# Re-staging the per-head mLSTM work (key and value transposes, gate weights, activation table preload) across the six projection tiles on ScalarE, VectorE and TensorE

A Trainium2 kernel in raw Bass, reviewed for correctness before it was run.

## The reference

~~~python
import math
import jax, jax.numpy as jnp
from jax import lax
import numpy as np
D_MODEL = 2048
BATCH = 1
SEQ = 256
DEPTH = 2
DEC_BATCH = 8
DEC_SEQ = 8
PAST_LEN = 2048
PAGE_SIZE = 128
M_HEADS = 8
M_DQK = D_MODEL // (2 * M_HEADS)
M_DV = D_MODEL // M_HEADS
M_CHUNK = 64
GATE_CAP = 15.0
H_DK = 128
H_HEADS = D_MODEL // H_DK
H_DV = D_MODEL // H_HEADS
H_FDIM = H_HEADS * H_DK
H_CHUNK = 32
FF_DIM = -(-8 * D_MODEL // (3 * 256)) * 256
N_MLSTM = (DEPTH + 1) // 2
N_HGRN = DEPTH // 2
M_IN = 2 * M_HEADS * M_DQK + 2 * M_HEADS * M_DV + 2 * M_HEADS
H_IN = 2 * H_FDIM + 2 * H_HEADS * H_DV
EPS = 1e-6
kernel_name = 'hybrid_mlstm_hgrn2_step'
def rms_norm(x, g):
    x32 = x.astype(jnp.float32)
    return x32 * lax.rsqrt(jnp.mean(x32 * x32, axis=-1, keepdims=True) + EPS) * g.astype(jnp.float32)
def to_chunks(a, L):
    B, T = a.shape[:2]
    return a.reshape(B, T // L, L, *a.shape[2:]).swapaxes(0, 1)
def from_chunks(a):
    NC, B, L = a.shape[:3]
    return a.swapaxes(0, 1).reshape(B, NC * L, *a.shape[3:])
def soft_cap(z):
    return GATE_CAP * jnp.tanh(z / GATE_CAP)
def mlstm_mixer(h, C0, n0, m0, w_in, b_gates, head_g, w_out):
    B, T, _ = h.shape
    proj = h @ w_in.astype(jnp.float32)
    s1 = M_HEADS * M_DQK
    s2 = M_HEADS * M_DV
    q, k, v, o, ig, fg = jnp.split(proj, [s1, 2 * s1, 2 * s1 + s2, 2 * s1 + 2 * s2, 2 * s1 + 2 * s2 + M_HEADS], axis=-1)
    q = q.reshape(B, T, M_HEADS, M_DQK)
    k = k.reshape(B, T, M_HEADS, M_DQK) * (M_DQK ** -0.5)
    v = v.reshape(B, T, M_HEADS, M_DV)
    b32 = b_gates.astype(jnp.float32)
    ig = soft_cap(ig + b32[:M_HEADS])
    lf = jax.nn.log_sigmoid(soft_cap(fg + b32[M_HEADS:]))
    L = math.gcd(T, M_CHUNK)
    causal = jnp.tril(jnp.ones((L, L), dtype=bool))
    def body(carry, xs):
        C, n, m = carry
        qc, kc, vc, igc, lfc = xs
        b = jnp.cumsum(lfc, axis=1)
        dlog = b[:, :, None, :] - b[:, None, :, :] + igc[:, None, :, :]
        dlog = jnp.where(causal[None, :, :, None], dlog, -jnp.inf)
        inter = b + m[:, None, :]
        m_t = jnp.maximum(inter, jnp.max(dlog, axis=2))
        w_intra = jnp.exp(dlog - m_t[:, :, None, :])
        w_inter = jnp.exp(inter - m_t)
        s = jnp.einsum('bthc,bjhc->btjh', qc, kc) * w_intra
        num = jnp.einsum('btjh,bjhv->bthv', s, vc) + w_inter[..., None] * jnp.einsum('bthc,bhcv->bthv', qc, C)
        den = jnp.sum(s, axis=2) + w_inter * jnp.einsum('bthc,bhc->bth', qc, n)
        hc = num / jnp.maximum(jnp.abs(den), jnp.exp(-m_t))[..., None]
        b_last = b[:, -1]
        g = b_last[:, None, :] - b + igc
        m_new = jnp.maximum(b_last + m, jnp.max(g, axis=1))
        w = jnp.exp(g - m_new[:, None, :])
        decay = jnp.exp(b_last + m - m_new)
        C_new = decay[..., None, None] * C + jnp.einsum('bjh,bjhc,bjhv->bhcv', w, kc, vc)
        n_new = decay[..., None] * n + jnp.einsum('bjh,bjhc->bhc', w, kc)
        return (C_new, n_new, m_new), hc
    carry0 = (C0.astype(jnp.float32), n0.astype(jnp.float32), m0.astype(jnp.float32))
    (C, n, m), hs = lax.scan(body, carry0, (to_chunks(q, L), to_chunks(k, L), to_chunks(v, L), to_chunks(ig, L), to_chunks(lf, L)))
    hs = rms_norm(from_chunks(hs), head_g.reshape(M_HEADS, M_DV))
    out = (hs.reshape(B, T, M_HEADS * M_DV) * jax.nn.sigmoid(o)) @ w_out.astype(jnp.float32)
    return out, C, n, m
def hgrn2_mixer(h, S0, lb, w_in, gn_g, w_out):
    B, T, _ = h.shape
    proj = h @ w_in.astype(jnp.float32)
    q, fpre, iv, g = jnp.split(proj, [H_FDIM, 2 * H_FDIM, 2 * H_FDIM + H_HEADS * H_DV], axis=-1)
    f = lb + (1.0 - lb) * jax.nn.sigmoid(fpre)
    lf = jnp.log(f).reshape(B, T, H_HEADS, H_DK)
    k = (1.0 - f).reshape(B, T, H_HEADS, H_DK)
    q = q.reshape(B, T, H_HEADS, H_DK) * (H_DK ** -0.5)
    iv = iv.reshape(B, T, H_HEADS, H_DV)
    L = math.gcd(T, H_CHUNK)
    causal = jnp.tril(jnp.ones((L, L), dtype=bool))
    def body(S, xs):
        qc, kc, lfc, ic = xs
        A = jnp.cumsum(lfc, axis=1)
        diff = jnp.where(causal[None, :, :, None, None], A[:, :, None] - A[:, None, :], -jnp.inf)
        wd = jnp.exp(diff)
        s = jnp.einsum('bthc,bjhc,btjhc->btjh', qc, kc, wd)
        oc = jnp.einsum('btjh,bjhv->bthv', s, ic) + jnp.einsum('bthc,bhcv->bthv', qc * jnp.exp(A), S)
        A_last = A[:, -1]
        S_new = jnp.exp(A_last)[..., None] * S + jnp.einsum('bjhc,bjhv->bhcv', kc * jnp.exp(A_last[:, None] - A), ic)
        return S_new, oc
    S, os_ = lax.scan(body, S0.astype(jnp.float32), (to_chunks(q, L), to_chunks(k, L), to_chunks(lf, L), to_chunks(iv, L)))
    o = rms_norm(from_chunks(os_), gn_g.reshape(H_HEADS, H_DV)).reshape(B, T, H_HEADS * H_DV)
    out = (o * jax.nn.silu(g)) @ w_out.astype(jnp.float32)
    return out, S
def swiglu_ffn(h, w_up, w_down):
    a, u = jnp.split(h @ w_up.astype(jnp.float32), 2, axis=-1)
    return (jax.nn.silu(a) * u) @ w_down.astype(jnp.float32)
def trunk(x, mC, mn, mm, hS, norm_mix_g, norm_ffn_g, norm_final_g, mlstm_w_in, mlstm_b_gates,
          mlstm_head_norm_g, mlstm_w_out, hgrn_w_in, hgrn_lower_bounds, hgrn_g_norm_g, hgrn_w_out,
          ffn_w_up, ffn_w_down):
    lb_all = jnp.cumsum(jax.nn.softmax(hgrn_lower_bounds.astype(jnp.float32), axis=0), axis=0)
    lb_all = lb_all - lb_all[0]
    Cs, ns, ms, Ss = [], [], [], []
    for i in range(DEPTH):
        h = rms_norm(x, norm_mix_g[i])
        j = i // 2
        if i % 2 == 0:
            out, C, n, m = mlstm_mixer(h, mC[j], mn[j], mm[j], mlstm_w_in[j], mlstm_b_gates[j],
                                       mlstm_head_norm_g[j], mlstm_w_out[j])
            Cs.append(C); ns.append(n); ms.append(m)
        else:
            out, S = hgrn2_mixer(h, hS[j], lb_all[i], hgrn_w_in[j], hgrn_g_norm_g[j], hgrn_w_out[j])
            Ss.append(S)
        x = x + out.astype(x.dtype)
        x = x + swiglu_ffn(rms_norm(x, norm_ffn_g[i]), ffn_w_up[i], ffn_w_down[i]).astype(x.dtype)
    y = rms_norm(x, norm_final_g).astype(x.dtype)
    return y, jnp.stack(Cs), jnp.stack(ns), jnp.stack(ms), jnp.stack(Ss)
def setup_inputs(seed: int = 0) -> dict:
    key = jax.random.key(seed)
    ks = jax.random.split(key, 24)
    nrm = jax.random.normal
    f32 = jnp.float32
    return {
        'x_prompt': nrm(ks[0], (BATCH, SEQ, D_MODEL), f32),
        'x_sample': nrm(ks[1], (DEC_BATCH, DEC_SEQ, D_MODEL), f32),
        'state_mlstm_C': 0.5 * nrm(ks[2], (N_MLSTM, DEC_BATCH, M_HEADS, M_DQK, M_DV), f32),
        'state_mlstm_n': jnp.abs(nrm(ks[3], (N_MLSTM, DEC_BATCH, M_HEADS, M_DQK), f32)),
        'state_mlstm_m': nrm(ks[4], (N_MLSTM, DEC_BATCH, M_HEADS), f32),
        'state_hgrn_S': 0.5 * nrm(ks[5], (N_HGRN, DEC_BATCH, H_HEADS, H_DK, H_DV), f32),
        'norm_mix_g': 1.0 + 0.02 * nrm(ks[6], (DEPTH, D_MODEL), f32),
        'norm_ffn_g': 1.0 + 0.02 * nrm(ks[7], (DEPTH, D_MODEL), f32),
        'norm_final_g': 1.0 + 0.02 * nrm(ks[8], (D_MODEL,), f32),
        'mlstm_w_in': nrm(ks[9], (N_MLSTM, D_MODEL, M_IN), f32) * D_MODEL ** -0.5,
        'mlstm_b_gates': jnp.concatenate([0.1 * nrm(ks[10], (N_MLSTM, M_HEADS), f32),
                                          3.0 + 3.0 * jax.random.uniform(ks[11], (N_MLSTM, M_HEADS), f32)], axis=-1),
        'mlstm_head_norm_g': 1.0 + 0.02 * nrm(ks[12], (N_MLSTM, M_HEADS * M_DV), f32),
        'mlstm_w_out': nrm(ks[13], (N_MLSTM, M_HEADS * M_DV, D_MODEL), f32) * (M_HEADS * M_DV) ** -0.5,
        'hgrn_w_in': nrm(ks[14], (N_HGRN, D_MODEL, H_IN), f32) * D_MODEL ** -0.5,
        'hgrn_lower_bounds': 0.1 * nrm(ks[15], (DEPTH, H_FDIM), f32),
        'hgrn_g_norm_g': 1.0 + 0.02 * nrm(ks[16], (N_HGRN, H_HEADS * H_DV), f32),
        'hgrn_w_out': nrm(ks[17], (N_HGRN, H_HEADS * H_DV, D_MODEL), f32) * (H_HEADS * H_DV) ** -0.5,
        'ffn_w_up': nrm(ks[18], (DEPTH, D_MODEL, 2 * FF_DIM), f32) * D_MODEL ** -0.5,
        'ffn_w_down': nrm(ks[19], (DEPTH, FF_DIM, D_MODEL), f32) * FF_DIM ** -0.5,
    }
def reference(x_prompt, x_sample, state_mlstm_C, state_mlstm_n, state_mlstm_m, state_hgrn_S,
              norm_mix_g, norm_ffn_g, norm_final_g, mlstm_w_in, mlstm_b_gates, mlstm_head_norm_g,
              mlstm_w_out, hgrn_w_in, hgrn_lower_bounds, hgrn_g_norm_g, hgrn_w_out, ffn_w_up, ffn_w_down):
    B = x_prompt.shape[0]
    zC = jnp.zeros((N_MLSTM, B, M_HEADS, M_DQK, M_DV), jnp.float32)
    zn = jnp.zeros((N_MLSTM, B, M_HEADS, M_DQK), jnp.float32)
    zm = jnp.zeros((N_MLSTM, B, M_HEADS), jnp.float32)
    zS = jnp.zeros((N_HGRN, B, H_HEADS, H_DK, H_DV), jnp.float32)
    y_prompt, C_p, n_p, m_p, S_p = trunk(
        x_prompt, zC, zn, zm, zS, norm_mix_g, norm_ffn_g, norm_final_g, mlstm_w_in, mlstm_b_gates,
        mlstm_head_norm_g, mlstm_w_out, hgrn_w_in, hgrn_lower_bounds, hgrn_g_norm_g, hgrn_w_out,
        ffn_w_up, ffn_w_down)
    y_sample, C_s, n_s, m_s, S_s = trunk(
        x_sample, state_mlstm_C, state_mlstm_n, state_mlstm_m, state_hgrn_S, norm_mix_g, norm_ffn_g,
        norm_final_g, mlstm_w_in, mlstm_b_gates, mlstm_head_norm_g, mlstm_w_out, hgrn_w_in,
        hgrn_lower_bounds, hgrn_g_norm_g, hgrn_w_out, ffn_w_up, ffn_w_down)
    return (y_prompt, y_sample, C_p, n_p, m_p, S_p, C_s, n_s, m_s, S_s)
_drawn_inputs = setup_inputs
def setup_inputs(seed=0):
    import zlib
    import numpy as np
    out = dict(_drawn_inputs(seed))
    spreads = {}
    factors = {'norm_final_g': 8.181,
     'mlstm_head_norm_g': 3.888,
     'hgrn_g_norm_g': 21.439,
     'norm_ffn_g': 2.93}
    for name, (base, spread) in spreads.items():
        noise = np.random.default_rng([zlib.crc32(name.encode()), seed]).standard_normal(out[name].shape)
        drawn = base * np.exp(spread * noise) if base else spread * noise
        out[name] = __import__('jax').numpy.asarray(drawn.astype(out[name].dtype))
    for name, factor in factors.items():
        out[name] = (out[name] * factor).astype(out[name].dtype)
    return out
~~~

## The kernel before

This version passed the check below.

Parts that the change does not touch are left out, as marked.

~~~python
from contextlib import ExitStack
import concourse.bass as bass
from concourse import mybir
P = 128
D = 2048
KT = D // P
TP = 256
NB, TB = 8, 8
TS = NB * TB
T = TP + TS
ROW_GROUPS = 4
TW = T + TS
MH, MDV = 8, 256
HH = 16
FF = 5632
GROUPS = ((0, 16), (16, 16), (32, 12))
EPS = 1e-6
CAP = 15.0
SEG = 64
LEVELS = (32, 16, 8, 4, 2, 1)
QK_SCALE = float(P) ** -0.5
FAR = 1e30
# ... lines 23 to 25 left out
ALU = mybir.AluOpType
ACT = mybir.ActivationFunctionType
EXP_LN_SET = "natural_log_exp_and_others"
# ... lines 29 to 61 left out
def trunk(nc, x_prompt, x_sample, C_in, n_in, m_in, S_in, norm_mix_g, norm_ffn_g, norm_final_g,
# ... lines 63 to 68 left out
    with ExitStack() as ctx:
        ctx.enter_context(nc.allow_non_contiguous_dma(reason="64 stabilisers and 16 biases, one word each"))
        def sb(name, shape, dt=F32):
            return ctx.enter_context(nc.sbuf_tensor(name, shape, dt))
        def sem(name):
            return ctx.enter_context(nc.semaphore(name))
# ... lines 75 to 103 left out
        GAIN_MIX, GAIN_FFN, GAIN_FINAL, GAIN_M, GAIN_H = (0, KT), (2 * KT, 3 * KT), 4 * KT, 5 * KT, 6 * KT
        ARENA = 9200
# ... lines 106 to 127 left out
        PICKED = 2 * TB
        NROWS = 2 * T + NB + TS
        R_DECAY, R_INTER, R_EM = T, T + NB, T + NB + TS
# ... lines 131 to 170 left out
        C = raw[:, 3, :].rearrange("p (b v) -> p b v", b=NB)
# ... lines 172 to 186 left out
        S = carve(NB, P)
# ... lines 188 to 199 left out
        bank = [ctx.enter_context(nc.psum_tensor(f"bank{i}", [P, 512], F32)) for i in range(8)]
        MX = bank[2:8]
        NEW_C, NEW_S = (0, 2, 3, 5), (0, 1, 2, 3)
# ... lines 203 to 206 left out
        X_PARTS = ((0, 4), (4, 10), (10, KT))
# ... lines 208 to 286 left out
        NORM_GAIN = (GAIN_MIX[0], GAIN_FFN[0], GAIN_MIX[1], GAIN_FFN[1], None)
# ... lines 288 to 317 left out
        def norm_act(act, r, evacuated):
            act.preload_act_table_set(EXP_LN_SET)
            need(act, evac_done, evacuated)
            act.wait_ge(sum_done, r + 1)
# ... lines 322 to 324 left out
        M_IN, M_OUT, H_IN, H_OUT = by_name["m_in"], by_name["m_out"], by_name["h_in"], by_name["h_out"]
# ... lines 326 to 458 left out
            pool.wait_ge(evac_done, H_IN.base + 1)
            pool.dma_start(S, S_src[0]).then_inc(S_landed, 16)
            def store_S(h):
                pool.wait_ge(g_S, h + 1)
                apart(pool)
                at = h
                pool.dma_start(S_dst[bass.ds(at, 1)], S).then_inc(S_stored, 16)
                pool.dma_start(S_prompt[0, 0, bass.ds(at, 1)], S_p).then_inc(S_stored, 16)
                pool.wait_ge(S_stored, 32 * (h + 1))
                apart(pool)
            with pool.Fori(0, HH - 1) as h:
                store_S(h)
                pool.dma_start(S, S_src[bass.ds(h + 1, 1)]).then_inc(S_landed, 16)
            store_S(HH - 1)
        @block.scalar
        def _(act):
            for row, v in ((0, norm_mix_g.rearrange("l (k p) -> (l k) p", p=P)),
                           (2 * KT, norm_ffn_g.rearrange("l (k p) -> (l k) p", p=P)),
                           (4 * KT, norm_final_g.rearrange("(k p) -> k p", p=P)),
                           (5 * KT, mlstm_head_norm_g.rearrange("l (k p) -> (l k) p", p=P)),
                           (6 * KT, hgrn_g_norm_g.rearrange("l (k p) -> (l k) p", p=P))):
                act.dma_start(vec_rows[row:row + v.shape[0], :], v).then_inc(gains_landed, 16)
            act.wait_ge(cols_kept, 1)
            for j in range(KT):
                x_tile_act(act, 0, j, j % 2)
                if j == 0:
                    act.wait_ge(wg_landed, 16)
                    act.wait_ge(wg_zero, 2)
                    wide = w_hi[:, 1, :].rearrange("p (k m) -> p k m", k=KT)
                    act.activation(wide[:, :, 0:MH], wg_raw[:, :, 0:MH], ACT.Copy)
                    act.activation(wide[:, :, 32:32 + MH], wg_raw[:, :, MH:], ACT.Copy).then_inc(wg_hi_ready, 1)
            act.wait_ge(consts_ready, 1)
            def gate_rows():
                act.wait_ge(gates_scaled, 1)
                for p0 in (0, 32):
                    act.activation(t_gate[p0:p0 + MH], z_gate[p0:p0 + MH], ACT.Tanh, scale=1.0 / CAP,
                                   bias=gate_bias[p0:p0 + MH, 1:2])
                act.drain()
                act.preload_act_table_set(EXP_LN_SET)
                act.activation(t_gate[32:32 + MH], t_gate[32:32 + MH], ACT.Exp, scale=-CAP)
                act.drain()
                act.activation(t_gate[32:32 + MH], t_gate[32:32 + MH], ACT.Ln, bias=ones[32:32 + MH, 0:1]).then_inc(gates_capped, 1)
                act.wait_ge(lb_diff, 1)
                act.activation(bound_cols[:, 0:2, :], bound_cols[:, 0:2, :], ACT.Exp).then_inc(lb_exp, 1)
                split_high(act, M_IN, 0, 2)
                act.wait_ge(gates_summed, 1)
                act.activation(rows8[:, R_EM:R_EM + T], row_m[0:MH], ACT.Exp, scale=-1.0)
                act.activation(row_w[0:MH], row_w[0:MH], ACT.Exp)
                act.activation(rows8[:, R_DECAY:R_EM], rows8[:, R_DECAY:R_EM], ACT.Exp).then_inc(gates_exp, 1)
                act.drain()
                act.activation(rows_main[0:MH], rows8[:, 0:R_EM], ACT.Copy)
                act.activation(rows_em[0:MH], rows8[:, R_EM:], ACT.Copy).then_inc(rows_hi, 1)
            def m2(h):
                act.wait_ge(m_turned, h + 1)
                need(act, m_C1, h)
                act.activation(k_tok, MX[2][:, 0:3 * P].rearrange("p (a b) -> p a b", a=3), ACT.Copy)
                act.activation(em, MX[1][:, 0:T], ACT.Copy)
                act.preload_act_table_set(EXP_LN_SET)
                act.wait_ge(m_expo, h + 1)
                act.activation(spread[:, :], MX[0][:, T:T + NB + TS], ACT.Copy).then_inc(m_kept, 1)
                act.activation(att, att, ACT.Exp, scale=-1.0).then_inc(m_weights, 1)
            def m4(h):
                act.wait_ge(m_vturned, h + 1)
                for i in range(2):
                    last = act.activation(v_tok[:, :, i * P:(i + 1) * P],
                                          MX[2 + i][:, 0:3 * P].rearrange("p (a b) -> p a b", a=3), ACT.Copy)
                last.then_inc(m_vkept, 1)
            def m6(h):
                act.wait_ge(m_old, h + 1)
                act.activation(old_tok, MX[5][:, 0:MDV], ACT.Copy).then_inc(m_old_kept, 1)
                act.wait_ge(m_num, h + 1)
                act.activation(den, MX[1][:, 0:T], ACT.Abs).then_inc(m_abs, 1)
                act.wait_ge(evac_done, M_IN.base + 6 * h + 6)
                act.activation(oT, oT, ACT.Sigmoid).then_inc(m_sig, 1)
                act.wait_ge(m_hs, h + 1)
                act.activation(vT[:, :, 0:T], hs, ACT.Square).then_inc(m_sq, 1)
            def m7(h):
                act.preload_act_table_set(EXP_LN_SET)
                act.wait_ge(m_sum, h + 1)
                act.activation(m_rs, MX[1][:, 0:T], ACT.Ln, scale=1.0 / MDV, bias=eps_col[:, :])
                act.drain()
                act.activation(m_rs, m_rs, ACT.Exp, scale=-0.5).then_inc(m_rstd, 1)
            def m_body(it, before):
                for s in range(6):
                    if not (s in (1, 2) and isinstance(it, int)):
                        split_high(act, M_IN, it, s)
                    if s == 0 and isinstance(it, int):
                        act.wait_ge(gates_done, 1)
                        split_high(act, M_IN, it, 1)
                        norm_act(act, 0, 0)
                        gate_rows()
                    if s == 0 and before is not None:
                        m6(before)
                    if s == 1 and before is not None:
                        m7(before)
                    if s == 2:
                        m2(it)
                    if s == 4:
                        m4(it)
            m_body(0, None)
            with act.Fori(1, MH) as it:
                m_body(it, it - 1)
            def keep_y(j, parity):
                act.wait_ge(y_turned, j + 1)
                apart(act)
                tile = MX[parity]
                at = j * P if isinstance(j, int) else act.snap(j * P)
                act.activation(y_tok[:, 0:2, bass.ds(at, P)], tile[:, 0:TP].rearrange("p (b c) -> p b c", b=2), ACT.Copy)
                act.activation(y_tok[0:TS, 2:3, bass.ds(at, P)],
                               tile[0:TS, TP:TP + P].rearrange("p (b c) -> p b c", b=1), ACT.Copy).then_inc(y_kept, 1)
            def x_phase(ph, r, boundary):
                for s in range(4):
                    if not (ph is H_OUT and s == 1):
                        split_high(act, ph, 0, s)
                    if ph is H_OUT and s == 0:
                        split_high(act, ph, 0, 1)
                    if s in boundary:
                        boundary[s]()
                    if s == 1 and ph is H_OUT:
                        act.wait_ge(S_stored, HH * 32)
                    if s and r is not None:
                        x_tile_act(act, r, s - 1, (s - 1) % 2)
                    if s > 1 and r == 4:
                        keep_y(s - 2, s % 2)
                with act.Fori(1, ph.iters) as it:
                    for s in range(4):
                        split_high(act, ph, it, s)
                        if r is not None:
                            x_tile_act(act, r, it * 4 + s - 1, (s - 1) % 2)
                        if r == 4:
                            keep_y(it * 4 + s - 2, s % 2)
            def ffn(layer, r_in, r_out):
                pairs = 0
                for g, (first, n) in enumerate(GROUPS):
                    up, down = by_name[f"up{layer}{g}"], by_name[f"down{layer}{g}"]
                    pairs = layer * (FF // P) + first
                    def gate_sigmoid(it, s):
                        pair = pairs + it * 2 + (s - 1) // 2
                        act.wait_ge(f_a, pair + 1)
                        act.activation(f_sig[:, (s - 1) // 2, :], fa[:, (s - 1) // 2, :], ACT.Sigmoid).then_inc(f_sig_done, 1)
                    for s in range(4):
                        split_high(act, up, 0, s)
                        if g == 0 and s == 0:
                            x_tile_act(act, r_in, KT - 1, (KT - 1) % 2)
                        if g == 0 and s == 1:
                            norm_act(act, r_in, up.base)
                        if s % 2:
                            gate_sigmoid(0, s)
                    with act.Fori(1, up.iters) as it:
                        for s in range(4):
                            split_high(act, up, it, s)
                            if s % 2:
                                gate_sigmoid(it, s)
                    x_phase(down, r_out if g == len(GROUPS) - 1 else None, {})
            x_phase(M_OUT, 1, {0: lambda: m6(MH - 1), 1: lambda: m7(MH - 1)})
# ... lines 614 to 626 left out
            def h3(h):
                act.preload_act_table_set(EXP_LN_SET)
                act.wait_ge(g_f, h + 1)
                act.activation(h_logf, hf, ACT.Ln).then_inc(g_logf, 1)
# ... lines 631 to 650 left out
            def h9(h):
                act.preload_act_table_set(EXP_LN_SET)
                act.wait_ge(g_sum, h + 1)
                act.activation(h_rs, MX[4][:, 0:T], ACT.Ln, scale=1.0 / P, bias=eps_col[:, :])
# ... lines 655 to 697 left out
            keep_y(KT - 1, (KT - 1) % 2)
            act.preload_act_table_set(EXP_LN_SET)
            act.wait_ge(sum_done, 5)
            for p0, cols in ((P, slice(0, 2)), (TS, slice(2, 3))):
# ... lines 702 to 711 left out
        def _(dve):
# ... lines 713 to 730 left out
            def gate_rows():
# ... lines 732 to 770 left out
                M = rows8[:, 0:T]
# ... lines 772 to 783 left out
                dve.tensor_tensor(rows8[:, R_DECAY:R_INTER], m0[:, :], M[:, TP + TB - 1:T:TB], ALU.subtract)
                dve.tensor_tensor(rows8[:, R_INTER:R_EM].rearrange("p (b t) -> p b t", b=NB),
                                  m0[:, :].rearrange("p (b a) -> p b a", a=1).to_broadcast((MH, NB, TB)), M_seq,
                                  ALU.subtract).then_inc(gates_summed, 1)
            def lower_bounds():
                dve.wait_ge(lb_exp, 1)
                dve.tensor_tensor(bounds[:, 1, :], bound_cols[:, 0, :], bound_cols[:, 1, :], ALU.add)
                dve.drain()
                dve.reciprocal(bounds[:, 1, :], bounds[:, 1, :])
                dve.drain()
                for l in range(2):
                    dve.tensor_tensor(bound_cols[:, 2 + l, :], bound_cols[:, l, :], bounds[:, 1, :], ALU.mult)
                dve.drain()
                dve.tensor_tensor(bounds[:, 0, :], bound_cols[:, 2, :], bound_cols[:, 3, :], ALU.add)
                dve.drain()
                dve.tensor_tensor(bounds[:, 0, :], bounds[:, 0, :], bound_cols[:, 2, :], ALU.subtract)
                dve.drain()
                dve.tensor_scalar(bounds[:, 1, :], bounds[:, 0, :], -1.0, 1.0, ALU.mult, ALU.add)
            def keep_gate_columns():
                dve.wait_ge(rows_turned, 1)
                turned = MX[1][:, 0:2 * 3 * MH].rearrange("p (w b h) -> p w b h", w=2, b=3)
                dve.tensor_copy(gate_cols[:, :, :, :], turned).then_inc(rows_kept, 1)
                dve.wait_ge(rows_hi, 1)
                for rows, cols in ((rows_main, slice(0, R_EM)), (rows_em, slice(R_EM, NROWS))):
                    last = dve.tensor_tensor(rows[32:32 + MH], rows8[:, cols], rows[0:MH].bitcast(F32), ALU.subtract)
                last.then_inc(rows_ready, 1)
                dve.drain()
                dve.memset(v_tok[:, 0:2, MDV:MDV + 1], 1.0)
                dve.memset(q_old, 0.0)
                dve.drain()
            def evac_scaled(out, b, scale=None, cols=slice(0, T)):
                src = bank[b][:, cols]
                if scale is None:
                    return dve.tensor_tensor(out, src, rstd[:, cols], ALU.mult)
                return dve.scalar_tensor_tensor(out, src, scale, rstd[:, cols], ALU.mult, ALU.mult)
            def evac_twice(out, b, scale=None):
                evac_scaled(out[:, 0:T], b, scale)
                return evac_scaled(out[:, T:TW], b, scale, slice(TP, T))
            def m_evac(h, s):
                dve.wait_ge(gemm_done, M_IN.base + 6 * h + s + 1)
                if s < 3:
                    out, scale = ((kT, QK_SCALE), (vT[:, 0, :], None), (vT[:, 1, :], None))[s]
                    evac_twice(out, s % 2, scale).then_inc(evac_done, 1)
                else:
                    evac_scaled((qT, oT[:, 0, :], oT[:, 1, :])[s - 3], s % 2).then_inc(evac_done, 1)
            def head_col(v, h):
                return v[:, bass.ds(h, 1)]
            def m1(h):
                need(dve, m_turned, h)
                dve.tensor_scalar(head_rows, ones[:, :], head_of_row[:, bass.ds(h, 1)], None, ALU.mult).then_inc(m_row, 1)
            def m2(h):
                dve.wait_ge(m_turned, h + 1)
                for out, src, blk in ((slice(0, TP), slice(0, TP), 0), (slice(TP, TP + P), slice(P, TP), 1),
                                      (slice(TP + P, TP + P + TS), slice(TP, T), 2)):
                    last = dve.scalar_tensor_tensor(att[:, out], MX[0][:, src], gate_cols[:, 0, blk, bass.ds(h, 1)],
                                                    penal[:, out], ALU.subtract, ALU.max)
                last.then_inc(m_expo, 1)
                dve.wait_ge(m_kept, h + 1)
                for blk in range(3):
                    last = dve.tensor_scalar(wk[:, blk, :], k_tok[:, blk, :], gate_cols[:, 1, blk, bass.ds(h, 1)], None, ALU.mult)
                last.then_inc(m_wk, 1)
            def m4(h):
                dve.drain()
                dve.tensor_tensor(qw, qT[:, TP:T], spread[:, NB:], ALU.mult)
                dve.tensor_tensor(one_by_one(q_old), by_group(qT[:, TP:T]), by_group(spread[:, NB:]), ALU.mult)
                dve.drain()
                dve.tensor_tensor(qn.rearrange("p (b t) -> p b t", b=NB), qw.rearrange("p (b t) -> p b t", b=NB),
                                  n_cols[:, :, bass.ds(h, 1)].to_broadcast((P, NB, TB)), ALU.mult).then_inc(m_qw, 1)
            def m5(h):
                dve.wait_ge(m_scores, h + 1)
                dve.wait_ge(m_weights, h + 1)
                dve.tensor_tensor(att, att, MX[0][:, 0:TP + P + TS], ALU.mult).then_inc(m_att, 1)
                dve.drain()
                dve.tensor_tensor(att_sums[:, 0:P], att[:, P:TP], att[:, TP:TP + P], ALU.add)
                dve.tensor_tensor(att_sums[:, P:], att[:, TP + P:], qn, ALU.add).then_inc(m_sums, 1)
                dve.wait_ge(m_vkept, h + 1)
                for u in range(2):
                    last = dve.tensor_scalar(v_half[:, u * MDV:(u + 1) * MDV], v_tok[:, 2, 0:MDV], half_mask[:, u:u + 1], None, ALU.mult)
                last.then_inc(m_vhalf, 1)
            def new_C(g):
                for u in range(2):
                    b = sequence(g, u)
                    last = dve.scalar_tensor_tensor(C[:, b, :], C[:, b, :], spread[:, b:b + 1],
                                                    MX[NEW_C[g]][:, u * MDV:(u + 1) * MDV], ALU.mult, ALU.add)
                return last
            def m6(h):
                dve.wait_ge(m_abs, h + 1)
                dve.tensor_tensor(den, den, em, ALU.max)
                dve.drain()
                dve.reciprocal(den, den)
                dve.drain()
                for i in range(2):
                    last = dve.tensor_tensor(hs[:, i, :], MX[2 + i][:, 0:T], den, ALU.mult)
                last.then_inc(m_hs, 1)
                dve.wait_ge(m_new0, h + 1)
                need(dve, C_stored, 32 * h)
                dve.tensor_copy(C_p, MX[4][:, 0:MDV])
                dve.tensor_copy(n_new[:, bass.ds(h + NB * MH, 1)], MX[4][:, MDV:MDV + 1])
                dve.tensor_tensor(n_kept.rearrange("p (b a) -> p b a", a=1), n_cols[:, :, bass.ds(h, 1)],
                                  spread[:, 0:NB].rearrange("p (b a) -> p b a", a=1), ALU.mult)
                dve.drain()
                dve.tensor_tensor(n_new[:, 0:NB * MH].rearrange("p (b h) -> p b h", b=NB)[:, :, bass.ds(h, 1)],
                                  n_kept.rearrange("p (b a) -> p b a", a=1),
                                  MX[4][:, MDV + 8:MDV + 8 + NB].rearrange("p (b a) -> p b a", a=1), ALU.add).then_inc(m_Cp, 1)
                dve.wait_ge(m_sq, h + 1)
                dve.tensor_tensor(vT[:, 0, 0:T], vT[:, 0, 0:T], vT[:, 1, 0:T], ALU.add).then_inc(m_sq_sum, 1)
            def m7(h):
                dve.wait_ge(m_rstd, h + 1)
                dve.wait_ge(m_sig, h + 1)
                for i in range(2):
                    dve.scalar_tensor_tensor(hs[:, i, :], hs[:, i, :], gains[:, bass.ds(GAIN_M + i + h * 2, 1)], m_rs,
                                             ALU.mult, ALU.mult)
                dve.drain()
                for i in range(2):
                    dve.tensor_tensor(g_hi[:, bass.ds(h * 2 + i, 1), :], hs[:, i:i + 1, :], oT[:, i:i + 1, :], ALU.mult)
                for i in range(2):
                    dve.tensor_tensor(oT[:, i, :], hs[:, i, :], oT[:, i, :], ALU.mult)
                dve.drain()
                for i in range(2):
                    last = dve.tensor_tensor(g_lo[:, bass.ds(h * 2 + i, 1), :], oT[:, i:i + 1, :],
                                             g_hi[:, bass.ds(h * 2 + i, 1), :].bitcast(F32), ALU.subtract)
                last.then_inc(m_gated, 1)
                dve.wait_ge(m_new1, h + 1)
                new_C(0)
                new_C(1).then_inc(m_C0, 1)
            def m8(h):
                new_C(2)
                new_C(3).then_inc(m_C1, 1)
            def m_body(it, before):
                for s in range(6):
                    if not (s in (1, 2) and isinstance(it, int)):
                        split_low(dve, M_IN, it, s)
                    if s == 0 and isinstance(it, int):
                        split_low(dve, M_IN, it, 1)
                        gate_rows()
                        split_low(dve, M_IN, 0, 2)
                        lower_bounds()
                        keep_gate_columns()
                    if s == 0 and before is not None:
                        m_evac(before, 5)
                        m6(before)
                    if s == 1 and before is not None:
                        m7(before)
                    if s == 2 and before is not None:
                        m8(before)
                    if s:
                        m_evac(it, s - 1)
                    if s in (1, 2, 4, 5):
                        {1: m1, 2: m2, 4: m4, 5: m5}[s](it)
            m_body(0, None)
            with dve.Fori(1, MH) as it:
                m_body(it, it - 1)
            def x_evac(ph, r, it, s):
                j = it * 4 + s
                dve.wait_ge(gemm_done, ph.base + j + 1)
                add = dve.tensor_tensor(x[:, bass.ds(j, 1), :], x[:, bass.ds(j, 1), :],
                                        bank[s % ph.banks][:, 0:T].rearrange("p (a t) -> p a t", a=1), ALU.add)
                add.then_inc(evac_done, 1)
                if r is not None:
                    dve.wait_ge(evac_done, ph.base + j + 1)
                    dve.sem_inc(x_done, 1)
                    x_tile_dve(dve, r, j, s % 2, isinstance(j, int) and j == 0)
            def x_phase(ph, r, boundary):
                for s in range(4):
                    if not (ph is H_OUT and s == 1):
                        split_low(dve, ph, 0, s)
                    if s in boundary:
                        boundary[s]()
                    if s:
                        x_evac(ph, r, 0, s - 1)
                with dve.Fori(1, ph.iters) as it:
                    for s in range(4):
                        split_low(dve, ph, it, s)
                        if s:
                            x_evac(ph, r, it, s - 1)
                        else:
                            x_evac(ph, r, it - 1, 3)
            def ffn(layer, r_in, previous):
                for g, (first, n) in enumerate(GROUPS):
                    up, down = by_name[f"up{layer}{g}"], by_name[f"down{layer}{g}"]
                    pairs = layer * (FF // P) + first
                    def evac(it, s):
                        u, pair = s // 2, it * 2 + s // 2
                        dve.wait_ge(gemm_done, up.base + it * 4 + s + 1)
                        if s % 2 == 0:
                            evac_scaled(fa[:, u, :], s).then_inc(evac_done, 1)
                            dve.wait_ge(evac_done, up.base + it * 4 + s + 1)
                            dve.sem_inc(f_a, 1)
                            return
                        evac_scaled(fu, s).then_inc(evac_done, 1)
                        dve.wait_ge(f_sig_done, pairs + pair + 1)
                        dve.tensor_tensor(f_sig[:, u, :], f_sig[:, u, :], fa[:, u, :], ALU.mult)
                        dve.drain()
                        dve.tensor_tensor(g_hi[:, bass.ds(pair, 1), :], f_sig[:, u:u + 1, :],
                                          fu.rearrange("p (a t) -> p a t", a=1), ALU.mult)
                        dve.tensor_tensor(f_full[:, u, :], f_sig[:, u, :], fu, ALU.mult)
                        dve.drain()
                        dve.tensor_tensor(g_lo[:, bass.ds(pair, 1), :], f_full[:, u:u + 1, :],
                                          g_hi[:, bass.ds(pair, 1), :].bitcast(F32), ALU.subtract).then_inc(f_hidden, 1)
                    for s in range(4):
                        split_low(dve, up, 0, s)
                        if s == 0:
                            x_evac(previous, r_in if g == 0 else None, 3, 3)
# ... lines 987 to 1017 left out
            def pair_diffs(h, i):
                for u in range(2):
                    l = LEVELS[2 * i + u]
                    w = level_width(l)
                    A = hA[:, 0:w].rearrange("p (n r) -> p n r", r=2 * l)
# ... lines 1023 to 1183 left out
        def _(pe):
# ... lines 1185 to 1222 left out
            def turn(mx, src, inc=None):
# ... lines 1224 to 1226 left out
                return last
            def m1(h):
                pe.wait_ge(m_row, h + 1)
                need(pe, m_rstd, h)
# ... lines 1231 to 1235 left out
                turn(2, kT).then_inc(m_turned, 1)
            def m3(h):
                pe.wait_ge(m_kept, h + 1)
                need(pe, m_C1, h)
                pe.wait_ge(evac_done, M_IN.base + 6 * h + 3)
                turn(2, vT[:, 0, :])
                turn(3, vT[:, 1, :]).then_inc(m_vturned, 1)
            def m4(h):
                pe.wait_ge(m_expo, h + 1)
                pe.wait_ge(evac_done, M_IN.base + 6 * h + 4)
                pe.matmul(MX[0][:, 0:TP], kT[:, 0:P], qT[:, 0:TP], start=True, stop=True)
                pe.matmul(MX[0][:, TP:TP + P], kT[:, P:TP], qT[:, P:TP], start=True, stop=True)
                pe.matmul(MX[0][:, TP + P:TP + P + TS], kT[:, TP:TW], qT[:, TP:T], start=True, stop=True).then_inc(m_scores, 1)
            picked = ident[:, :].rearrange("p (g r) -> p g r", g=4)[:, :, 0:PICKED]
            def causal(out, left, start):
                pe.matmul(out[:, 0:TP], left(0), att[:, 0:TP], start=start, stop=True, skip_group_check=True)
                pe.matmul(out[:, P:TP], left(1), att[:, TP:TP + P], start=False, stop=True, skip_group_check=True)
                return pe.matmul(out[:, TP:T], left(2), att[:, TP + P:], start=False, stop=True, skip_group_check=True)
            def new_C():
                for g in range(ROW_GROUPS):
                    last = pe.matmul(MX[NEW_C[g]][:, 0:2 * MDV], wk[group(g), 2, :], v_half[group(g), :], start=True, stop=True)
                return last
            def old_states(h, k):
                if k == 6:
                    pe.wait_ge(m_qw, h + 1)
                    pe.wait_ge(C_landed, 16 * (h + 1))
                    for u in range(2):
                        for g in range(ROW_GROUPS):
                            last = pe.matmul(MX[5][group(g), 0:MDV], old_queries(q_old, g, u), C[:, 2 * g + u, :],
                                             start=(u == 0), stop=(u == 1), skip_group_check=True)
                    last.then_inc(m_old, 1)
            def m5(h):
                pe.wait_ge(m_att, h + 1)
                for i in range(2):
                    causal(MX[2 + i], lambda blk: v_tok[:, blk, i * P:(i + 1) * P], True)
                pe.wait_ge(m_sums, h + 1)
                pe.matmul(MX[1][:, 0:P], ones[:, :], att[:, 0:P], start=True, stop=True)
                pe.matmul(MX[1][:, P:T], ones[:, :], att_sums, start=True, stop=True)
                pe.wait_ge(m_old_kept, h + 1)
                for i in range(2):
                    last = pe.matmul(MX[2 + i][:, TP:T], old_tok[:, i * P:(i + 1) * P], picked, start=False, stop=True, skip_group_check=True)
                last.then_inc(m_num, 1)
                need(pe, m_Cp, h)
                pe.wait_ge(m_wk, h + 1)
                for b in range(2):
                    pe.matmul(MX[4][:, 0:MDV + 1], wk[:, b, :], v_tok[:, b, :], start=(b == 0), stop=(b == 1))
                pe.matmul(MX[4][:, MDV + 8:MDV + 8 + NB], wk[:, 2, :], seq_mask[:, :], start=True, stop=True).then_inc(m_new0, 1)
            def m6(h):
                pe.wait_ge(m_sq_sum, h + 1)
                pe.matmul(MX[1][:, 0:T], ones[:, :], vT[:, 0, 0:T], start=True, stop=True).then_inc(m_sum, 1)
                pe.wait_ge(m_vhalf, h + 1)
                need(pe, m_C1, h)
                new_C().then_inc(m_new1, 1)
            def m_body(it, before):
                for s in range(6):
                    if s == 2 and isinstance(it, int):
                        pe.wait_ge(evac_done, 1)
                    products(pe, M_IN, it, s, h_hi, h_lo, (lambda k: old_states(it, k)) if s == 5 else None)
                    if s == 1 and isinstance(it, int):
                        rows_to_columns()
                    if s == 0 and before is not None:
                        m6(before)
                    if s in (1, 3, 4, 5):
                        {1: m1, 3: m3, 4: m4, 5: m5}[s](it)
            m_body(0, None)
            with pe.Fori(1, MH) as it:
                m_body(it, it - 1)
            def turn_y(j, parity):
                pe.wait_ge(y_gained, j + 1)
                need(pe, y_kept, j - 1)
                for b, n in enumerate((P, P, TS)):
                    last = pe.transpose(MX[parity][0:n, b * P:(b + 1) * P], y_T[:, parity, b * P:b * P + n], ident[:, :])
                last.then_inc(y_turned, 1)
            def x_phase(ph, before_k, first_tile=0):
                def between(it, s):
                    if ph is phases[-1]:
                        return lambda k: turn_y(it * 4 + s - 1, (s - 1) % 2) if k == 8 else None
                for s in range(first_tile, 4):
                    products(pe, ph, 0, s, g_hi, g_lo, before_k if s == 0 else between(0, s))
                with pe.Fori(1, ph.iters) as it:
                    for s in range(4):
                        products(pe, ph, it, s, g_hi, g_lo, between(it, s))
            def ffn(layer, r_in):
                for g, (first, n) in enumerate(GROUPS):
                    up, down = by_name[f"up{layer}{g}"], by_name[f"down{layer}{g}"]
                    def x_ready(k):
                        pe.wait_ge(x_lo_done, r_in * KT + k + 1)
                    for s in range(4):
                        products(pe, up, 0, s, h_hi, h_lo, x_ready if g == 0 and s == 0 else None)
                        if g == 0 and s == 0:
                            norm_pe(pe, r_in)
                    with pe.Fori(1, up.iters) as it:
                        for s in range(4):
                            products(pe, up, it, s, h_hi, h_lo)
                    hidden = layer * (FF // P) + first
                    x_phase(down, lambda k: pe.wait_ge(f_hidden, hidden + k + 1))
            def mixer_rest(k):
                if k == KT - 2:
                    m6(MH - 1)
                    pe.wait_ge(m_gated, MH)
            x_phase(M_OUT, mixer_rest)
            pe.transpose(MX[0][0:(NB + 1) * MH, 0:P], n_new[:, :], ident[:, :]).then_inc(n_turned, 1)
            ffn(0, 1)
            def near_products(mx, li, left, right):
                for b in range(near_width(li) // 32):
                    for j in range(ROW_GROUPS if b < 2 else 2):
                        c = slice(b * P + 32 * j, b * P + 32 * j + 32)
                        last = pe.matmul(MX[mx][group(j), 32 * b:32 * b + 32], left[:, c], right[:, c], start=True, stop=True)
                return last
            def h4(h):
                pe.wait_ge(evac_done, H_IN.base + 4 * h + 4)
                turn(0, hi_T)
                pe.wait_ge(g_factors, h + 1)
                for a in range(2):
                    for j in range(2):
                        pe.matmul(MX[1][group(j), a * SEG:(a + 1) * SEG], k0[:, a * P + 32 * j:a * P + 32 * j + 32],
                                  q0[:, a * P + SEG:(a + 1) * P], start=True, stop=True)
                pe.wait_ge(g_pair[0], h + 1)
                for b in range(2):
                    for j in (0, 2):
                        c = b * P + 32 * j
# ... lines 1357 to 1461 left out
_INS = ["x_prompt", "x_sample", "state_mlstm_C", "state_mlstm_n", "state_mlstm_m", "state_hgrn_S", "norm_mix_g",
        "norm_ffn_g", "norm_final_g", "mlstm_w_in", "mlstm_b_gates", "mlstm_head_norm_g", "mlstm_w_out", "hgrn_w_in",
        "hgrn_lower_bounds", "hgrn_g_norm_g", "hgrn_w_out", "ffn_w_up", "ffn_w_down"]
_OUTS = [(1, TP, D), (NB, TB, D), (1, 1, MH, P, MDV), (1, 1, MH, P), (1, 1, MH), (1, 1, HH, P, P),
         (1, NB, MH, P, MDV), (1, NB, MH, P), (1, NB, MH), (1, NB, HH, P, P)]
def kernel(**inputs):
# ... lines 1468 to 1473 left out
    for name in _INS:
        a = _np.ascontiguousarray(inputs[name])
        arrays[f"in_{name}_dram"] = a
        args.append(nc.dram_tensor(f"in_{name}_dram", a.shape, _mybir.dt.from_np(a.dtype), kind="ExternalInput").ap())
    for i, shape in enumerate(_OUTS):
        args.append(nc.dram_tensor(f"out_{i}_dram", shape, F32, kind="ExternalOutput").ap())
# ... lines 1480 to 1483 left out
~~~

## The change

The change moves the small per-head mLSTM steps later in the six-tile projection pipeline, so that no engine stands waiting for another in the middle of a weight split or an evacuation. ScalarE's `m2` and `m4` each run one stage later, VectorE's scaling of the keys becomes its own step `m3` at stage 3, and TensorE transposes the values at stage 4 just before the scores. The activation table preload in `m2` is dropped, because the exp/ln set is already active when `m2` runs.

~~~diff
--- before.py
+++ after.py
@@ -512,9 +512,8 @@
                 act.wait_ge(m_turned, h + 1)
                 need(act, m_C1, h)
                 act.activation(k_tok, MX[2][:, 0:3 * P].rearrange("p (a b) -> p a b", a=3), ACT.Copy)
                 act.activation(em, MX[1][:, 0:T], ACT.Copy)
-                act.preload_act_table_set(EXP_LN_SET)
                 act.wait_ge(m_expo, h + 1)
                 act.activation(spread[:, :], MX[0][:, T:T + NB + TS], ACT.Copy).then_inc(m_kept, 1)
                 act.activation(att, att, ACT.Exp, scale=-1.0).then_inc(m_weights, 1)
             def m4(h):
@@ -550,11 +549,11 @@
                     if s == 0 and before is not None:
                         m6(before)
                     if s == 1 and before is not None:
                         m7(before)
-                    if s == 2:
+                    if s == 3:
                         m2(it)
-                    if s == 4:
+                    if s == 5:
                         m4(it)
             m_body(0, None)
             with act.Fori(1, MH) as it:
                 m_body(it, it - 1)
@@ -837,8 +836,9 @@
                                       (slice(TP + P, TP + P + TS), slice(TP, T), 2)):
                     last = dve.scalar_tensor_tensor(att[:, out], MX[0][:, src], gate_cols[:, 0, blk, bass.ds(h, 1)],
                                                     penal[:, out], ALU.subtract, ALU.max)
                 last.then_inc(m_expo, 1)
+            def m3(h):
                 dve.wait_ge(m_kept, h + 1)
                 for blk in range(3):
                     last = dve.tensor_scalar(wk[:, blk, :], k_tok[:, blk, :], gate_cols[:, 1, blk, bass.ds(h, 1)], None, ALU.mult)
                 last.then_inc(m_wk, 1)
@@ -925,8 +925,10 @@
                     if s == 1 and before is not None:
                         m7(before)
                     if s == 2 and before is not None:
                         m8(before)
+                    if s == 3:
+                        m3(it)
                     if s:
                         m_evac(it, s - 1)
                     if s in (1, 2, 4, 5):
                         {1: m1, 2: m2, 4: m4, 5: m5}[s](it)
@@ -1294,10 +1296,12 @@
                     if s == 1 and isinstance(it, int):
                         rows_to_columns()
                     if s == 0 and before is not None:
                         m6(before)
-                    if s in (1, 3, 4, 5):
-                        {1: m1, 3: m3, 4: m4, 5: m5}[s](it)
+                    if s == 4:
+                        m3(it)
+                    if s in (1, 4, 5):
+                        {1: m1, 4: m4, 5: m5}[s](it)
             m_body(0, None)
             with pe.Fori(1, MH) as it:
                 m_body(it, it - 1)
             def turn_y(j, parity):
~~~

## The check

The check is the build for the chip, then a run in the instruction-level simulator with its race detector on. The run must end, and the outputs must be finite and agree with the reference within bounds. The ways it can end:

A. it passes
B. a data race: two accesses to the same memory (SBUF, PSUM or DRAM) that nothing orders, a PSUM bank conflict among them
C. a semaphore race: a wait that different increments can meet, or an increment or clear that is not ordered with a wait and can change what the wait sees
D. deadlock or hang: instructions wait on each other for ever, whether the build finds the cycle, the simulator stops, or the run times out
E. NaN or inf turns up in an output or on the way
F. wrong values: finite, but they differ from the reference by more than the check allows
G. a read of memory that was never written or still holds another tile's data, or an access out of bounds
H. the build refuses the kernel: no space, an operand or instruction that the hardware rules do not allow, or a check of the builder such as low-precision accumulation
I. the chip stops the program with an error

## The review, before the run

Stage order for head h after the change:
- ScalarE: `split_high(h,3)`, `m2`, `split_high(h,4)`, `split_high(h,5)`, `m4`.
- VectorE: `m2` at stage 2, `m3` before `m_evac(h,2)` at stage 3, `m4` at stage 4, `m5` at stage 5.
- TensorE: `products(h,4)`, `m3`, `m4`, `products(h,5)`, `m5`.

**Least trusted: `v_tok`, MX[2] and MX[3] between ScalarE `m4` and TensorE `m5`.**
- ScalarE `m4` reads `MX[2 + i][:, 0:3 * P]` (columns 0 to 383), writes `v_tok`, and signals `m_vkept`.
- TensorE `m5` runs `causal(MX[2 + i], lambda blk: v_tok[...], True)`. It reads `v_tok` and overwrites columns 0 to 319 of the same two banks.
- TensorE never waits on `m_vkept`. Its only wait before `causal` is `pe.wait_ge(m_att, h + 1)`.
- VectorE raises `m_att` after `m_scores` and `m_weights` alone. `m_weights` comes from ScalarE `m2`, which precedes `m4`. `dve.wait_ge(m_vkept, h + 1)` stands after both `m_att` and `m_sums`.

Before the change the order was implicit. ScalarE ran `m4` at stage 4 and then `split_high(h,5)`, and TensorE needs that split for `products(h,5)`, which precedes `m5`. In-order ScalarE therefore carried the edge.

Now `m4` follows `split_high(h,5)`, so that edge is gone. Other paths, checked one by one:
- `split_low(h,5)` needs only the split that precedes `m4`.
- `m_qw` and `C_landed` in `old_states` do not involve ScalarE `m4`.
- `m_old_kept` does follow `m4` on ScalarE, but TensorE waits for it only after both `causal` calls.
- `m_vhalf` follows `m_vkept`, but TensorE waits for it in `m6`, in the next body.

So for every head there is an unordered write and read of `v_tok`, and an unordered PSUM read and overwrite of MX[2] and MX[3]. In simulated time `products(h,5)` probably hides it and the values may be right. A detector that follows ordering should still report it. On the chip, two engines in one bank and quadrant at once raise a collision, as the Trainium skill's PSUM page states.

**Other buffers, found safe.**
- MX[2] keys: TensorE `m3` still waits `m_kept` before the value transposes overwrite them.
- MX[0]: `m4` writes columns 0 to 447, over the spread columns 320 to 391. `m3` has already waited `m_kept`, and `m4` waits `m_expo`.
- MX[1]: `em` is copied before `m_weights`. TensorE reuses the bank after `m_att`, which includes `m_weights`.
- MX[3] and MX[5], left by the previous head's `new_C`: `need(pe, m_C1, h)` in `m3` precedes both uses.
- `k_tok` and `wk`: VectorE `m3` waits `m_kept`. Earlier readers of `wk` are done, since `m7(h-1)` waited `m_new1`. TensorE `m5` waits `m_wk`.
- `spread`: VectorE passes `m_kept` at stage 3, before `m4` uses it at stage 4. ScalarE rewrites it only after `m_C1`.
- `v_tok` against the previous head's readers: `m_vturned` follows TensorE `m5(h-1)`, and `m_expo` follows VectorE `m5(h-1)`.

**Counts and deadlock.** Each semaphore still rises once per head. VectorE waiting for `m_kept` before `m_evac(h,2)` needs ScalarE stage 3, which needs `m_turned` from TensorE stage 1 and `m_expo` from VectorE stage 2. `products(h,2)` and `products(h,3)` need evacuations already made. `products(h,4)` needs `m_evac(h,2)`, which comes after `m3`. No cycle appears.

**Activation table.** `m7(before)`, or `gate_rows` for head 0, loads the exp/ln set. Only `Copy` runs between that and the `Exp` in `m2`, so dropping the preload is safe.

**Shapes, dtypes, numerics.** These are unchanged.

Chances: A 0.08, B 0.85, C 0.01, D 0.02, E 0.005, F 0.015, G 0.005, H 0.01, I 0.005.

Forecast: B

## The result

The version failed with a data race.

~~~text
RaceCondition: Single-core race (core 0)
READ(arena) without proper synchronization with prior op WRITE(arena) which is Activation instruction #68, but this READ is only synchronized with Activation instructions through #67.
Prior Instruction I-1403 : ACT Activation wait:S[m_vturned]>=1 out=[dt.float32@arena_set+2496:[[9200, 128], [257, 3], [1, 128]]] in=[dt.float32@bank4_set:[[512, 128], [1, 384]], 0, 1, 0] func=ActivationFunctionType.Copy 
Current Instruction I-6924 :  PE Matmult wait:S[m_att]>=1 out=[dt.float32@bank4_set:[[512, 128], [1, 256]]] in=[dt.float32@arena_set+4163:[[9200, 128], [1, 256]], dt.float32@arena_set+2496:[[9200, 128], [1, 128]]] start_tensor_calc=True stop_tensor_calc=True tile_size=(128, 128) tile_position=(0, 0) 
~~~

## The repair

A later version passed the same check. Against the failing version:

~~~diff
--- before.py
+++ after.py
@@ -1262,18 +1262,19 @@
                     pe.wait_ge(m_qw, h + 1)
                     pe.wait_ge(C_landed, 16 * (h + 1))
                     for u in range(2):
                         for g in range(ROW_GROUPS):
                             last = pe.matmul(MX[5][group(g), 0:MDV], old_queries(q_old, g, u), C[:, 2 * g + u, :],
                                              start=(u == 0), stop=(u == 1), skip_group_check=True)
                     last.then_inc(m_old, 1)
             def m5(h):
                 pe.wait_ge(m_att, h + 1)
+                pe.wait_ge(m_vkept, h + 1)
                 for i in range(2):
                     causal(MX[2 + i], lambda blk: v_tok[:, blk, i * P:(i + 1) * P], True)
                 pe.wait_ge(m_sums, h + 1)
                 pe.matmul(MX[1][:, 0:P], ones[:, :], att[:, 0:P], start=True, stop=True)
                 pe.matmul(MX[1][:, P:T], ones[:, :], att_sums, start=True, stop=True)
                 pe.wait_ge(m_old_kept, h + 1)
                 for i in range(2):
                     last = pe.matmul(MX[2 + i][:, TP:T], old_tok[:, i * P:(i + 1) * P], picked, start=False, stop=True, skip_group_check=True)
                 last.then_inc(m_num, 1)
~~~

## Why

**The two accesses.** MX is `bank[2:8]`, so MX[2] is bank 4.

- The write is the first activation of ScalarE `m4`. It reads `MX[2 + i][:, 0:3 * P]` with i = 0, which is bank 4, 384 columns. It writes `v_tok[:, :, i * P:(i + 1) * P]`, which is three rows of 128 at a stride of 257 (MDV + 1), from arena offset 2496.
- The read is the first matmul of `causal(MX[2 + i], lambda blk: v_tok[:, blk, i * P:(i + 1) * P], True)` in TensorE `m5`. Its 128-column operand starts at the same offset, 2496, and its output is 256 columns of bank 4.

The waits `m_vturned>=1` and `m_att>=1` come from `h + 1` with h = 0, so the report is for the first head. `m5` is the same code for every head.

**Why nothing orders them.** `m5` waits only for `m_att` before `causal`. VectorE raises `m_att` after waiting for `m_scores` and `m_weights`. ScalarE raises `m_weights` at the end of `m2`, which precedes `m4` in its program. VectorE waits for `m_vkept` only after it has raised `m_att` and `m_sums`. So `m_att` says nothing about `m4`.

Before the change another path covered this. ScalarE ran `m4` at stage 4 and `split_high` for tile 5 after it. TensorE's `products` for tile 5 (body left out) consume that split, as far as the names and the passing run show, and run before `m5`. In-order ScalarE therefore carried `m4` ahead of `m5`, with no wait that names it.

With `if s == 5: m4(it)`, `m4` comes after the tile-5 split, and that path now ends one step too early. The message agrees: the write is Activation #68 and TensorE is synchronized only through #67. #67 is probably the last activation of that split, but `split_high` is left out, so this is not settled.

**A second pair on the same line.** The same matmuls overwrite MX[2] and MX[3], which `m4` may still be reading. That PSUM pair is equally unordered in the code. The run stopped at the `v_tok` read and never reported the PSUM pair.

**The repair.** `pe.wait_ge(m_vkept, h + 1)` before `causal` is the whole repair, and it is a cure. `m_vkept` is raised by the last activation of `m4` (i = 1). ScalarE is in order, so at that point both copies have read their banks and written `v_tok`. The edge therefore covers the `v_tok` read and both bank overwrites. The semaphore rises once per head, so `h + 1` is the right value.

It closes no cycle. `m4` waits for `m_vturned`, which TensorE `m3` raises at stage 4, before TensorE reaches `m5` at stage 5.

VectorE's own `m_vkept` wait stays, because VectorE reads `v_tok` itself for `v_half`.

**What has nothing to do with it.** The dropped preload, VectorE's new `m3` and ScalarE's `m2` at stage 3 are unchanged in the version that passed. TensorE's `m3` at stage 4 also stays, and it is not the missing edge. Moving ScalarE's `m4` back to stage 4 might restore the old implicit path, but it would come next to the new place of TensorE's `m3`; not run.

**Not settled.** No output values were printed, so the evidence does not show whether the early read ever returned wrong data.

## On a chip

The missing order is real on a chip: if TensorE reached `causal` before ScalarE finished `m4`, it could read old `v_tok` data, and a TensorE write meeting a ScalarE read in one bank and quadrant raises a collision error and can corrupt the read, as the Trainium skill's PSUM page states. Whether they would meet in time is not shown, since the tile-5 products run on TensorE in between and may hide it. This rests on the code and that page; no chip run is shown.

## The review in hindsight

The review was right in letter and in place. The deciding step was to ask what had ordered `m4` before `m5` in the old version, and not only which waits stand in `m5` now. It found that "In-order ScalarE therefore carried the edge" through the tile-5 split, and it wrote "Now `m4` follows `split_high(h,5)`, so that edge is gone."

It then tried other paths one by one: `m_qw`, `C_landed`, `m_old_kept`, `m_vhalf` and the low split. It argued for each that it excludes `m4` or that TensorE waits for it too late. In particular it noticed that VectorE waits for `m_vkept` only after `m_att` is raised, so `m_att` cannot stand in for it.

It named the buffer of the reported race, `v_tok`, and MX[2], whose bank 4 both printed instructions use; MX[3] does not appear in the message. It also kept the value question apart from the ordering question, which is why it chose B over F. The run bears out B and does not test its guess that the values may be right.

## What to carry to other kernels

When a step moves to another stage on an in-order engine, list the consumers that were ordered after it only because a later instruction of that engine raised the semaphore they wait for. Once that later instruction comes first, each such consumer needs another ordering path from the moved step, such as its own wait on it. Check the wait at the consumer itself: a semaphore that another engine waits for after it has already released the consumer does not order that consumer through that release. Check the source banks of the moved copy as well as its destination, because the consumer may overwrite them.
